# A change to a kernel

A Trainium2 kernel in Tile. Each change is traced through the code before it is run; then its result is given, and at the end why.

## The inputs

From the reference program:

~~~python
D_MODEL = 2048
BATCH = 1
SEQ = 512
DEPTH = 2
MIX = D_MODEL
D_MLA = MIX // 2
D_CONV = MIX - D_MLA
N_HEADS = 8
NOPE_DIM = 128
ROPE_DIM = 64
V_DIM = D_MLA // N_HEADS
QK_DIM = NOPE_DIM + ROPE_DIM
Q_LORA = 512
KV_LORA = 256
ROPE_THETA = 10000.0
Q_BLOCK = 128
CONV_K = 31
IN_COLS = Q_LORA + KV_LORA + ROPE_DIM + D_MLA + 2 * D_CONV + D_CONV
EPS = 1e-6
kernel_name = "hybrid_mla_conformer_conv_headgroups"
_drawn_inputs = setup_inputs
def setup_inputs(seed: int = 0) -> dict:
    key = jax.random.key(seed)
    ks = jax.random.split(key, 24)
    f32 = jnp.float32
    def w(k, shape, fan_in):
        return jax.random.normal(k, shape, f32) * (fan_in ** -0.5)
    def gain(k, shape):
        return 1.0 + 0.05 * jax.random.normal(k, shape, f32)
    def small(k, shape):
        return 0.02 * jax.random.normal(k, shape, f32)
    x = jax.random.normal(ks[0], (BATCH, SEQ, D_MODEL), f32)
    c = jax.random.normal(ks[1], (BATCH, D_MODEL), f32)
    offsets = jax.random.randint(ks[2], (BATCH, 1), 0, 1024, dtype=jnp.int32)
    positions = offsets + jnp.arange(SEQ, dtype=jnp.int32)[None, :]
    return {
        'x': x,
        'c': c,
        'positions': positions,
        'ada_w': w(ks[3], (DEPTH, D_MODEL, 3 * D_MODEL), D_MODEL),
        'ada_b': small(ks[4], (DEPTH, 3 * D_MODEL)),
        'norm_g': gain(ks[5], (DEPTH, D_MODEL)),
        'w_in': w(ks[6], (DEPTH, D_MODEL, IN_COLS), D_MODEL),
        'q_lat_g': gain(ks[7], (DEPTH, Q_LORA)),
        'w_q_up': w(ks[8], (DEPTH, Q_LORA, N_HEADS * QK_DIM), Q_LORA),
        'kv_lat_g': gain(ks[9], (DEPTH, KV_LORA)),
        'w_kv_up': w(ks[10], (DEPTH, KV_LORA, N_HEADS * (NOPE_DIM + V_DIM)), KV_LORA),
        'q_norm_g': gain(ks[11], (DEPTH, QK_DIM)),
        'k_norm_g': gain(ks[12], (DEPTH, QK_DIM)),
        'glu_b': small(ks[13], (DEPTH, 2 * D_CONV)),
        'dw_w': w(ks[14], (DEPTH, CONV_K, D_CONV), CONV_K),
        'dw_b': small(ks[15], (DEPTH, D_CONV)),
        'conv_ln_g': gain(ks[16], (DEPTH, D_CONV)),
        'conv_ln_b': small(ks[17], (DEPTH, D_CONV)),
        'w_pw': w(ks[18], (DEPTH, D_CONV, D_CONV), D_CONV),
        'b_pw': small(ks[19], (DEPTH, D_CONV)),
        'w_out': w(ks[20], (DEPTH, MIX, D_MODEL), MIX),
    }
def setup_inputs(seed=0):
    import zlib
    import numpy as np
    out = dict(_drawn_inputs(seed))
    spreads = {}
    factors = {'ada_b': 3.003,
     'q_lat_g': 8.0,
     'kv_lat_g': 4.418,
     'q_norm_g': 8.0,
     'k_norm_g': 8.0,
     'glu_b': 8.0,
     'dw_b': 6.359,
     'conv_ln_g': 3.281,
     'conv_ln_b': 8.0,
     'b_pw': 6.014}
    for name, (base, spread) in spreads.items():
        noise = np.random.default_rng([zlib.crc32(name.encode()), seed]).standard_normal(out[name].shape)
        drawn = base * np.exp(spread * noise) if base else spread * noise
        out[name] = __import__('jax').numpy.asarray(drawn.astype(out[name].dtype))
    for name, factor in factors.items():
        out[name] = (out[name] * factor).astype(out[name].dtype)
    return out
~~~

## The kernel

This version passes the check below.

~~~python
import math
from contextlib import ExitStack
import concourse.bass as bass
import concourse.tile as tile
from concourse import mybir
from concourse.masks import make_identity
from concourse._compat import with_exitstack
F32 = mybir.dt.float32
F32R = mybir.dt.float32r
I32 = mybir.dt.int32
AF = mybir.ActivationFunctionType
ALU = mybir.AluOpType
AX = mybir.AxisListType
P = 128
S = 512
D = 2048
KC = D // P
NT = S // P
DEPTH = 2
H = 8
DC = 1024
NCC = DC // P
CK = 31
EPS = 1e-6
QKD = 192
SCALE = 1.0 / math.sqrt(QKD)
MASKV = -(2.0 ** 100)
TWO_PI = 2.0 * math.pi
C1 = 6.28125
C2 = float.fromhex("0x1.fb4p-10")
C3 = TWO_PI - C1 - C2
MAGIC = 12582912.0
VOFF = {}
_o = 0
NA = 64
for _n, _w in (("ada_b", 48), ("norm_g", 16), ("qlg", 4), ("kvlg", 2), ("qng", 1), ("kng", 1), ("krg", 1),
               ("krs", 1), ("qrg", 1), ("qrs", 1),
               ("glu_v", 8), ("glu_g", 8), ("dw_b", 8), ("lng", 8), ("lnb", 8), ("bpw", 8), ("dw", 8 * CK)):
    VOFF[_n] = _o
    _o += _w
NV = _o
@with_exitstack
def hybrid_trunk(ctx, tc, xT, c, pos, invf, vec, adaT, w_s, w_t, w_kr, w_q, w_kv, w_pw, w_o, outT):
    nc = tc.nc
    V, A, T = nc.vector, nc.scalar, nc.tensor
    cp = ctx.enter_context(tc.tile_pool(name="cp", bufs=1))
    lp = ctx.enter_context(tc.tile_pool(name="lp", bufs=2))
    wp = ctx.enter_context(tc.tile_pool(name="wp", bufs=2))
    big = ctx.enter_context(tc.tile_pool(name="big", bufs=22))
    mid = ctx.enter_context(tc.tile_pool(name="mid", bufs=1))
    pp = ctx.enter_context(tc.tile_pool(name="pp", bufs=2, space=bass.MemoryType.PSUM))
    dp = ctx.enter_context(tc.tile_pool(name="dp", bufs=1, space=bass.MemoryType.DRAM))
    x1d = dp.tile([KC, P, S], F32, tag="x1d", name="x1d")
    cd = dp.tile([NCC // 2, P, 2, S], F32, tag="cd", name="cd")
    uid = [0]
    def nm(s):
        uid[0] += 1
        return f"{s}_{uid[0]}"
    def r4(n):
        return big.tile([P, 2, S], F32R, tag="r4", name=nm(n))
    def r4f(n):
        return big.tile([P, 2, S], F32, tag="r4", name=nm(n))
    def f2(n, tag="t", bufs=2, pool=None):
        if tag == "t":
            return tmp[0].tile([P, S], F32, tag=tag, bufs=tmp[1], name=nm(n))
        return (pool or mid).tile([P, S], F32, tag=tag, bufs=bufs, name=nm(n))
    tmp = [None, 0]
    def use_tmp(pool, bufs):
        tmp[0], tmp[1] = pool, bufs
    NM, NU = 13, 3
    WENG = SENG = nc.gpsimd
    AENG = V
    F0 = (1.5, .75, 1, 1.5, 1)
    F1 = (2, 1, 1, 2, 1)
    VBUD = 5.0
    NB = {'mm': 1, 'up': 2, 's': 2, 'pz': 2, 'cv': 1}
    def psum(tag, n):
        return pp.tile([P, S], F32, tag=tag, bufs=NB[tag], name=nm(n))
    WT = ['mm', 'up', 'up']
    wtn = [0]
    def wpsum(n):
        wtn[0] += 1
        return psum(WT[wtn[0] % len(WT)], n)
    def f(ap):
        return ap.bitcast(F32)
    def ms(n):
        return f2(n, "m", NM)
    phase = ExitStack()
    sp = phase.enter_context(tc.tile_pool(name="sp", bufs=1))
    use_tmp(sp, 3)
    ident = cp.tile([P, P], F32, tag="ident", name="ident")
    make_identity(nc, ident)
    ones = cp.tile([P, P], F32, tag="ones", name="ones")
    V.memset(ones, 1.0)
    identr = cp.tile([P, P], F32R, tag="identr", name="identr")
    A.copy(out=identr, in_=ident)
    maskf = f2("maskf")[:, 0:P]
    V.memset(maskf, 0.0)
    nc.gpsimd.affine_select(out=maskf, in_=maskf, compare_op=ALU.is_ge, fill=MASKV, base=0,
                            pattern=[[-1, P]], channel_multiplier=1)
    maskr = cp.tile([P, P], F32R, tag="maskr", name="maskr")
    A.copy(out=maskr, in_=maskf)
    halves = cp.tile([P, 2], F32, tag="halves", name="halves")
    V.memset(halves, 0.0)
    V.memset(halves[0:64, 0:1], 1.0)
    V.memset(halves[64:128, 1:2], 1.0)
    cosT = cp.tile([P, S], F32, tag="cosT", name="cosT")
    sinT = cp.tile([P, S], F32, tag="sinT", name="sinT")
    def rope_tables():
        posi = sp.tile([P, S], I32, tag="t", bufs=3, name="posi")
        nc.sync.dma_start(out=posi, in_=pos.partition_broadcast(P))
        iv = cp.tile([P, 1], F32, tag="iv", name="iv")
        nc.sync.dma_start(out=iv, in_=invf)
        ang, rd = f2("ang"), f2("rd")
        V.tensor_copy(out=ang, in_=posi)
        V.tensor_scalar(out=ang, in0=ang, scalar1=iv, scalar2=None, op0=ALU.mult)
        V.tensor_scalar(out=rd, in0=ang, scalar1=1.0 / TWO_PI, scalar2=MAGIC, op0=ALU.mult, op1=ALU.add)
        V.tensor_scalar(out=rd, in0=rd, scalar1=MAGIC, scalar2=None, op0=ALU.subtract)
        for cc in (C1, C2, C3):
            V.scalar_tensor_tensor(out=ang, in0=rd, scalar=-cc, in1=ang, op0=ALU.mult, op1=ALU.add)
        V.tensor_scalar(out=ang, in0=ang, scalar1=3.1415925, scalar2=-3.1415925, op0=ALU.min, op1=ALU.max)
        A.activation(out=sinT, in_=ang, func=AF.Sin)
        for p0 in (0, 64):
            V.tensor_scalar(out=sinT[p0:p0 + 32], in0=sinT[p0:p0 + 32], scalar1=-1.0, scalar2=None, op0=ALU.mult)
        V.tensor_scalar(out=rd, in0=ang, scalar1=-1.0, scalar2=None, op0=ALU.mult)
        V.tensor_max(out=rd, in0=rd, in1=ang)
        V.tensor_scalar(out=rd, in0=rd, scalar1=-1.0, scalar2=math.pi / 2, op0=ALU.mult, op1=ALU.add)
        A.activation(out=cosT, in_=rd, func=AF.Sin)
    def rsqrt_small(x, y, t):
        V.tensor_scalar(out=y.bitcast(I32), in0=x.bitcast(I32), scalar1=-0.5, scalar2=1597463007.0,
                        op0=ALU.mult, op1=ALU.add)
        cc = 1.0
        for it in range(3):
            if it == 0:
                V.tensor_mul(out=t, in0=y, in1=x)
            else:
                V.scalar_tensor_tensor(out=t, in0=y, scalar=cc, in1=x, op0=ALU.mult, op1=ALU.mult)
            V.tensor_mul(out=t, in0=t, in1=y)
            V.scalar_tensor_tensor(out=y, in0=t, scalar=-3.0, in1=y, op0=ALU.add, op1=ALU.mult)
            cc *= 0.25
        V.tensor_scalar(out=y, in0=y, scalar1=-0.125, scalar2=None, op0=ALU.mult)
    def token_sums(sq, rhs=None):
        ps = psum("pz", "st")
        rhs = ones[0:sq.shape[0], 0:1] if rhs is None else rhs
        w = rhs.shape[1]
        for i in range(NT):
            T.matmul(out=ps[:, i * w:(i + 1) * w], lhsT=sq[:, i * P:(i + 1) * P], rhs=rhs, start=True, stop=True)
        return ps[:, 0:NT] if w == 1 else ps[:, 0:NT * w].rearrange("p (i w) -> p i w", w=w)
    def token_bc(v):
        dg = f2("dg")
        dgv = dg.rearrange("p (i d) -> p i d", i=NT)
        V.tensor_mul(out=dgv, in0=ident.unsqueeze(1).to_broadcast([P, NT, P]),
                     in1=v.unsqueeze(2).to_broadcast([P, NT, P]))
        pb = psum("pz", "stb")
        for i in range(NT):
            T.matmul(out=pb[:, i * P:(i + 1) * P], lhsT=ones, rhs=dgv[:, i], start=True, stop=True)
        return pb
    def token_rsqrt_bc(sqsum, n, out):
        sm = lp.tile([P, 3, NT], F32, tag="sm", name=nm("sm"))
        V.tensor_scalar(out=sm[:, 0], in0=token_sums(sqsum), scalar1=1.0 / n, scalar2=EPS, op0=ALU.mult, op1=ALU.add)
        rsqrt_small(sm[:, 0], sm[:, 1], sm[:, 2])
        A.copy(out=out, in_=token_bc(sm[:, 1]))
    def load_w(src, a, b):
        raw = wp.tile([P, 1024], F32, tag="raw", bufs=3, name=nm("raw"))
        rawv = raw[:, :a * b].rearrange("p (a b) -> p a b", a=a)
        nc.sync.dma_start(out=rawv, in_=src)
        return rawv
    def split_w(rawv, eng):
        a, b = rawv.shape[1:]
        hi = wp.tile([P, 512], F32R, tag="hi", bufs=4, name=nm("hi"))
        lo = wp.tile([P, 512], F32R, tag="lo", bufs=4, name=nm("lo"))
        hiv = hi[:, :a * b].rearrange("p (a b) -> p a b", a=a)
        lov = lo[:, :a * b].rearrange("p (a b) -> p a b", a=a)
        A.copy(out=hiv, in_=rawv)
        i = eng.tensor_tensor(out=lov, in0=rawv, in1=f(hiv), op=ALU.subtract)
        if eng is nc.gpsimd:
            tc.keep_in_program_order(i)
        return hiv, lov
    def mm3(ps, whi, wlo, mhi, mlo, start, stop):
        T.matmul(out=ps, lhsT=whi, rhs=mhi, start=start, stop=False)
        T.matmul(out=ps, lhsT=whi, rhs=mlo, start=False, stop=False)
        T.matmul(out=ps, lhsT=wlo, rhs=mhi, start=False, stop=stop)
    def wtile(ps, src, mov, starts, eng):
        for k0 in starts:
            raw = load_w(src[:, k0:k0 + 8, :], 8, P)
            for q in (0, 4):
                hi, lo = split_w(raw[:, q:q + 4], eng)
                for k in range(4):
                    m = mov[k0 + q + k]
                    mm3(ps, hi[:, k], lo[:, k], m[:, 0], m[:, 1], k0 == starts[0] and q + k == 0,
                        k0 == starts[-1] and q + k == 7)
            yield
    bgq = []
    def bg(budget):
        while bgq and budget > 0:
            cost, fn = bgq.pop(0)
            fn()
            budget -= cost
    avec, lvec, mods = [], [None], []
    for l in range(DEPTH):
        t = lp.tile([P, NA], F32, tag="avec", name=nm("avec"))
        nc.sync.dma_start(out=t, in_=vec[l, :, 0:NA])
        avec.append(t)
        mods.append(lp.tile([P, 48], F32, tag="mod", name=nm("mod")))
    def vv(l, n, j=0, w=1):
        o = VOFF[n] + j
        return avec[l][:, o:o + w] if o < NA else lvec[0][:, o - NA:o - NA + w]
    class Gemv:
        def __init__(self, pool, bufs):
            self.pool, self.bufs = pool, bufs
            self.cb = pool.tile([P, D], F32, tag="cb", bufs=1, name=nm("cb"))
            nc.sync.dma_start(out=self.cb, in_=c.partition_broadcast(P))
            A.activation(out=self.cb, in_=self.cb, func=AF.Silu)
        def block(self, l, b):
            t = self.pool.tile([P, D], F32, tag="ada", bufs=self.bufs, name=nm("ada"))
            nc.sync.dma_start(out=t, in_=adaT[l, b])
            V.tensor_tensor_reduce(out=t, in0=t, in1=self.cb, scale=1.0, scalar=vv(l, "ada_b", b),
                                   op0=ALU.mult, op1=ALU.add, accum_out=mods[l][:, b:b + 1])
    def shift(l, j):
        return mods[l][:, j:j + 1]
    def gs(l, j):
        return mods[l][:, 16 + j:17 + j]
    def gate(l, j):
        return mods[l][:, 32 + j:33 + j]
    def make_gs(l, j, w=1):
        sl = mods[l][:, 16 + j:16 + j + w]
        V.scalar_tensor_tensor(out=sl, in0=sl, scalar=1.0, in1=vv(l, "norm_g", j, w), op0=ALU.add, op1=ALU.mult)
    def make_h(l, j, x, rstd):
        h = r4("h")
        V.tensor_mul(out=x, in0=x, in1=rstd)
        A.activation(out=x, in_=x, func=AF.Identity, bias=shift(l, j), scale=gs(l, j))
        A.copy(out=h[:, 0], in_=x)
        V.tensor_sub(out=h[:, 1], in0=x, in1=f(h[:, 0]))
        return h
    def square_sum(acc, x, j):
        if j == 0:
            A.activation(out=acc, in_=x, func=AF.Square)
        else:
            sq = f2("sq")
            A.activation(out=sq, in_=x, func=AF.Square)
            V.tensor_add(out=acc, in0=acc, in1=sq)
    def first_x():
        xs = []
        acc = ms("acc")
        for j in range(0, KC, 2):
            t = r4f("x")
            nc.sync.dma_start(out=t, in_=xT[j:j + 2].rearrange("k p t -> p k t"))
            for e in range(2):
                square_sum(acc, t[:, e], j + e)
                xs.append(t[:, e])
        return xs, acc
    def layer(l, xs, acc):
        last = l == DEPTH - 1
        lvec[0] = lp.tile([P, NV - NA], F32, tag="lvec", bufs=1, name=nm("lvec"))
        nc.sync.dma_start(out=lvec[0], in_=vec[l, :, NA:NV])
        vt = lambda n, j=0, w=1: vv(l, n, j, w)
        rstd = ms("rstd")
        token_rsqrt_bc(acc, D, rstd)
        tags = [t for t in ("up", "mm", "s", "pz", "cv") for _ in range(NB[t])]
        def chunk(tiles, src, hj, start, stop):
            raw = load_w(src, 8, P)
            for q in (0, 4):
                hi, lo = split_w(raw[:, q:q + 4], SENG)
                for n in range(4):
                    mm3(tiles[q + n], hi[:, n], lo[:, n], hj[:, 0], hj[:, 1], start, stop)
        def w_first(j):
            return w_s[l, j].rearrange("p (a b) -> p a b", a=8)
        h, part = [], [None] * H
        if l == 0:
            g = Gemv(sp, 3)
            def modulated(j):
                g.block(0, 16 + j)
                make_gs(0, j)
                g.block(0, j)
                h.append(make_h(0, j, xs[j], rstd))
            mg = [psum(t, "z") for t in tags]
            for j in range(8):
                modulated(j)
                chunk(mg, w_t[l, 0:H, :, j, :].rearrange("a p b -> p a b"), h[j], j == 0, j == 7)
            for n in range(H):
                part[n] = ms("part")
                (A.copy if n % 2 else V.tensor_copy)(out=part[n], in_=mg[n])
            first = [psum(t, "z") for t in tags]
            for j in range(8):
                modulated(j + 8)
                chunk(first, w_first(j), h[j], j == 0, False)
            for j in range(8, KC):
                chunk(first, w_first(j), h[j], False, j == KC - 1)
        else:
            first = [psum(t, "z") for t in tags]
            for j in range(KC):
                h.append(make_h(l, j, xs[j], rstd))
                chunk(first, w_first(j), h[j], j == 0, j == KC - 1)
        phase.close()
        ap = phase.enter_context(tc.tile_pool(name=f"ap{l}", bufs=1))
        use_tmp(ap, 2)
        sstat = lp.tile([P, 3, 2, NT], F32, tag="sstat", name=nm("sstat"))
        lat = []
        sacc = [f2("qss", "pr", 2, ap), f2("kvss", "pr", 2, ap)]
        for n in range(6):
            z = first[n]
            gcol = vt("qlg", n) if n < 4 else vt("kvlg", n - 4)
            t = r4("lat")
            A.activation(out=t[:, 0], in_=z, func=AF.Copy, scale=gcol)
            V.scalar_tensor_tensor(out=t[:, 1], in0=z, scalar=gcol, in1=f(t[:, 0]), op0=ALU.mult, op1=ALU.subtract)
            square_sum(sacc[n // 4], z, n % 4)
            lat.append(t)
        lat_q, lat_kv = lat[:4], lat[4:]
        mout = [None] * H
        u_tiles = [None] * NCC
        glub = lp.tile([P, 8], F32, tag="glub", name=nm("glub"))
        V.tensor_scalar(out=glub, in0=vt("glu_g", 0, 8), scalar1=0.5, scalar2=None, op0=ALU.mult)
        def mg_tile(j):
            z = psum("mm", "mg")
            yield from wtile(z, w_t[l, j], h, (0, 8) if part[j] is None else (8,), WENG)
            if part[j] is not None:
                V.tensor_add(out=part[j], in0=z, in1=part[j])
                z = part[j]
            m = part[j] if part[j] is not None else ms("mg")
            th = f2("mth")
            A.activation(out=th, in_=z, func=AF.Tanh, scale=0.5)
            V.scalar_tensor_tensor(out=m, in0=th, scalar=1.0, in1=z, op0=ALU.add, op1=ALU.mult)
            mout[j] = m
        def glu_gate(j, zg):
            u = mid.tile([P, S + CK - 1], F32, tag="u", bufs=NU, name=nm("u"))
            V.memset(u[:, 0:CK - 1], 0.0)
            A.activation(out=u[:, CK - 1:], in_=zg, func=AF.Tanh, scale=0.5, bias=glub[:, j:j + 1])
            V.tensor_scalar(out=u[:, CK - 1:], in0=u[:, CK - 1:], scalar1=0.5, scalar2=0.5, op0=ALU.mult, op1=ALU.add)
            u_tiles[j] = u
        def glu_val(j, zv):
            u = u_tiles[j]
            V.scalar_tensor_tensor(out=u[:, CK - 1:], in0=zv, scalar=vt("glu_v", j), in1=u[:, CK - 1:],
                                   op0=ALU.add, op1=ALU.mult)
        csum = ms("csum")
        def conv_ops(j):
            u = u_tiles[j]
            box = []
            def tap(k):
                w = vt("dw", j * CK + k)
                if k == 0:
                    box.append(psum("cv", "cv"))
                    V.tensor_scalar(out=box[0], in0=u[:, 0:S], scalar1=w, scalar2=vt("dw_b", j),
                                    op0=ALU.mult, op1=ALU.add)
                else:
                    if k == CK - 1:
                        box.append(mid.tile([P, S], F32, tag="co", bufs=1, name=nm("co")))
                    V.scalar_tensor_tensor(out=box[-1], in0=u[:, k:k + S], scalar=w, in1=box[0],
                                           op0=ALU.mult, op1=ALU.add)
            def end():
                o = box[1]
                nc.sync.dma_start(out=cd[j // 2, :, j % 2], in_=o)
                if j == 0:
                    A.copy(out=csum, in_=o)
                else:
                    V.tensor_add(out=csum, in0=csum, in1=o)
            bgq.extend((0.6, lambda k=k: tap(k)) for k in range(CK))
            bgq.append((0.6, end))
        def conv_tile(j):
            for fn, is_gate in ((glu_gate, 1), (glu_val, 0)):
                z = psum("mm", "z")
                yield from wtile(z, w_t[l, 8 + 2 * (j - 1) + is_gate], h, (0, 8), WENG)
                fn(j, z)
            conv_ops(j)
        glu_gate(0, first[7])
        glu_val(0, first[6])
        conv_ops(0)
        def filler():
            for j in range(H):
                yield from mg_tile(j)
                if 2 <= j:
                    yield from conv_tile(j - 1)
            yield from conv_tile(7)
        filling = filler()
        due = [0]
        def fill(n):
            due[0] += n
            while due[0] >= 1:
                due[0] -= 1
                if next(filling, 0) is None:
                    bg(VBUD)
        FA, FB, FC, FD, FE = F0 if l == 0 else F1
        kz = psum("mm", "kz")
        for k0 in (0, 8):
            raw = load_w(w_kr[l, :, k0:k0 + 8, :], 8, 64)
            for q in (0, 4):
                cb = wp.tile([P, 4, P], F32R, tag="hi", bufs=4, name=nm("krw"))
                A.copy(out=cb[:, :, 0:64], in_=raw[:, q:q + 4])
                V.tensor_sub(out=cb[:, :, 64:128], in0=raw[:, q:q + 4], in1=f(cb[:, :, 0:64]))
                for k in range(4):
                    kk = k0 + q + k
                    if kk:
                        T.matmul(out=kz[0:64], lhsT=cb[:, k, 0:64], rhs=h[kk][:, 1], start=False, stop=False)
                    T.matmul(out=kz, lhsT=cb[:, k, :], rhs=h[kk][:, 0], start=kk == 0, stop=kk == KC - 1)
                    if kk == 0:
                        T.matmul(out=kz[0:64], lhsT=cb[:, k, 0:64], rhs=h[kk][:, 1], start=False, stop=False)
        fill(FA)
        rlat = lp.tile([P, 2, NT], F32, tag="rlat", name=nm("rlat"))
        rlat2 = lp.tile([P, 2, NT], F32, tag="rlat2", name=nm("rlat2"))
        for q, n in ((0, 512), (1, 256)):
            V.tensor_scalar(out=sstat[:, 0, q], in0=token_sums(sacc[q]), scalar1=1.0 / n, scalar2=EPS,
                            op0=ALU.mult, op1=ALU.add)
        rsqrt_small(sstat[:, 0], rlat, sstat[:, 2])
        V.tensor_mul(out=rlat2, in0=rlat, in1=rlat)
        V.tensor_mul(out=sstat[:, 1, 1], in0=sstat[:, 0, 1], in1=rlat[:, 1])
        def rotate(x, n, g, gs, out):
            sw = f2("sw")
            for p0 in range(0, n, 64):
                A.copy(out=sw[p0:p0 + 32], in_=x[p0 + 32:p0 + 64])
                A.copy(out=sw[p0 + 32:p0 + 64], in_=x[p0:p0 + 32])
            V.scalar_tensor_tensor(out=out[0:n], in0=x[0:n], scalar=g[0:n], in1=cosT[0:n], op0=ALU.mult, op1=ALU.mult)
            V.scalar_tensor_tensor(out=sw[0:n], in0=sw[0:n], scalar=gs[0:n], in1=sinT[0:n], op0=ALU.mult, op1=ALU.mult)
            V.tensor_add(out=out[0:n], in0=out[0:n], in1=sw[0:n])
        krs = lp.tile([P, NT], F32, tag="krs", name=nm("krs"))
        RK = ap.tile([P, 2, S], F32R, tag="RK", name=nm("RK"))
        k1, k2 = f2("k1"), f2("k2")
        A.copy(out=k2[0:64], in_=kz[64:128])
        V.tensor_add(out=k1[0:64], in0=kz[0:64], in1=k2[0:64])
        ksq = f2("ksq")
        A.activation(out=ksq[0:64], in_=k1[0:64], func=AF.Square)
        V.tensor_copy(out=krs, in_=token_sums(ksq[0:64]))
        kr = f2("kr", "kfb", 2, ap)
        rotate(k1, 64, vt("krg"), vt("krs"), kr)
        V.tensor_mul(out=kr[0:64], in0=token_bc(sstat[:, 1, 1])[0:64], in1=kr[0:64])
        for p0 in (0, 64):
            A.copy(out=RK[p0:p0 + 64, 0], in_=kr[0:64])
            V.tensor_sub(out=RK[p0:p0 + 64, 1], in0=kr[0:64], in1=f(RK[0:64, 0]))
        def split_evac(z, g, tag, n):
            t = ap.tile([P, 2, S], F32R, tag=tag, bufs=2, name=nm(n))
            A.activation(out=t[:, 0], in_=z, func=AF.Copy, scale=g)
            V.scalar_tensor_tensor(out=t[:, 1], in0=z, scalar=g, in1=f(t[:, 0]), op0=ALU.mult, op1=ALU.subtract)
            return t
        def up_pair(p):
            pst = lp.tile([P, 5, NT, 4], F32, tag="pst", name=nm("pst"))
            qst, kst, ms_, y, t = (pst[:, q] for q in range(5))
            def square_stat(z, dst, rows=slice(0, P)):
                sq = f2("sq")
                A.activation(out=sq[rows], in_=z[rows], func=AF.Square)
                return sq
            raw = load_w(w_kv[l, p], 8, P)
            hi, lo = split_w(raw[:, 0:4], AENG)
            KT = []
            for e in range(2):
                z = psum("up", "kz")
                for k in range(2):
                    n = 2 * e + k
                    mm3(z, hi[:, n], lo[:, n], lat_kv[k][:, 0], lat_kv[k][:, 1], k == 0, k == 1)
                KT.append(split_evac(z, vt("kng"), "KT", "KT"))
                sq = f2("sq")
                A.activation(out=sq, in_=z, func=AF.Square)
                V.tensor_copy(out=kst[:, :, e], in_=token_sums(sq))
            fill(FB)
            raw_n = load_w(w_q[l, p, :, 0:8], 8, P)
            raw_r = load_w(w_q[l, p, :, 8:12], 4, P)
            QT = []
            for e in range(3):
                hi, lo = split_w(raw_n[:, 4 * e:4 * e + 4] if e < 2 else raw_r, AENG)
                z = psum("up", "qz")
                for k in range(4):
                    mm3(z, hi[:, k], lo[:, k], lat_q[k][:, 0], lat_q[k][:, 1], k == 0, k == 3)
                sq = f2("sq")
                A.activation(out=sq, in_=z, func=AF.Square)
                if e < 2:
                    QT.append(split_evac(z, vt("qng"), "QT", "QT"))
                    V.tensor_copy(out=qst[:, :, e], in_=token_sums(sq))
                else:
                    V.tensor_copy(out=qst[:, :, 2:4], in_=token_sums(sq, halves))
                    qr = f2("qr")
                    rotate(z, P, vt("qrg"), vt("qrs"), qr)
                    R = []
                    for e2 in range(2):
                        r = ap.tile([P, S], F32R, tag="R", bufs=2, name=nm("R"))
                        a, b = (slice(64 * e2, 64 * e2 + 64), slice(64 - 64 * e2, 128 - 64 * e2))
                        A.copy(out=r[a], in_=qr[a])
                        V.tensor_sub(out=r[b], in0=qr[a], in1=f(r[a]))
                        R.append(r)
                fill(FB)
            raw = load_w(w_kv[l, p, :, 4:8], 4, P)
            hi, lo = split_w(raw, AENG)
            vt4 = [mid.tile([P, 2, 256], F32R, tag="m", bufs=NM, name=nm("v")) for _ in range(4)]
            vhv = [vt4[i // 2][:, i % 2] for i in range(NT)]
            vlv = [vt4[2 + i // 2][:, i % 2] for i in range(NT)]
            for i in range(NT):
                tk = slice(i * P, (i + 1) * P)
                z = psum("up", "vz")[:, 0:256]
                for k in range(2):
                    wh, wl = (a[:, 2 * k:2 * k + 2].rearrange("p e d -> p (e d)") for a in (hi, lo))
                    T.matmul(out=z, lhsT=lat_kv[k][:, 0, tk], rhs=wh, start=k == 0, stop=False)
                    T.matmul(out=z, lhsT=lat_kv[k][:, 1, tk], rhs=wh, start=False, stop=False)
                    T.matmul(out=z, lhsT=lat_kv[k][:, 0, tk], rhs=wl, start=False, stop=k == 1)
                A.activation(out=vhv[i], in_=z, func=AF.Copy, scale=rlat[:, 1, i:i + 1])
                V.scalar_tensor_tensor(out=vlv[i], in0=z, scalar=rlat[:, 1, i:i + 1], in1=f(vhv[i]),
                                       op0=ALU.mult, op1=ALU.subtract)
            b2 = lambda a: a.unsqueeze(2).to_broadcast([P, NT, 2])
            V.tensor_add(out=ms_[:, :, 0:2], in0=qst[:, :, 0:2], in1=qst[:, :, 2:4])
            V.tensor_mul(out=ms_[:, :, 0:2], in0=ms_[:, :, 0:2], in1=b2(rlat2[:, 0]))
            V.tensor_mul(out=ms_[:, :, 2:4], in0=kst[:, :, 0:2], in1=b2(rlat2[:, 1]))
            V.tensor_add(out=ms_[:, :, 2:4], in0=ms_[:, :, 2:4], in1=b2(krs))
            V.tensor_scalar(out=ms_, in0=ms_, scalar1=1.0 / QKD, scalar2=EPS, op0=ALU.mult, op1=ALU.add)
            rsqrt_small(ms_, y, t)
            V.scalar_tensor_tensor(out=t[:, :, 0:2], in0=y[:, :, 0:2], scalar=SCALE, in1=b2(rlat[:, 0]),
                                   op0=ALU.mult, op1=ALU.mult)
            V.tensor_mul(out=t[:, :, 2:4], in0=y[:, :, 2:4], in1=b2(rlat[:, 1]))
            return KT, QT, R, vhv, vlv, t
        def key_factor(sc, e):
            kf = f2("kf", "kfb", 2, ap)
            A.copy(out=kf, in_=token_bc(sc[:, :, 2 + e]))
            return kf
        def attend(e, KT, QT, R, kf, sc):
            pt = ap.tile([P, 2, 2, 5 * P], F32R, tag="pt", name=nm("pt"))
            sm = lp.tile([P, 4, NT], F32, tag="smx", name=nm("smx"))
            rh = slice(64 * e, 64 * e + 64)
            for i in range(NT):
                n = (i + 1) * P
                tk = slice(i * P, n)
                z = psum("s", "sc")
                T.matmul(out=z[:, :n], lhsT=QT[:, 0, tk], rhs=KT[:, 0, :n], start=True, stop=False)
                T.matmul(out=z[:, :n], lhsT=QT[:, 1, tk], rhs=KT[:, 0, :n], start=False, stop=False)
                T.matmul(out=z[:, :n], lhsT=QT[:, 0, tk], rhs=KT[:, 1, :n], start=False, stop=False)
                T.matmul(out=z[:, tk], lhsT=identr, rhs=maskr, start=False, stop=False)
                T.matmul(out=z[:, :n], lhsT=R[:, tk], rhs=RK[:, 0, :n], start=False, stop=False)
                T.matmul(out=z[:, :n], lhsT=R[rh, tk], rhs=RK[rh, 1, :n], start=False, stop=True)
                mx, nb, sums, rec = (sm[:, q, i:i + 1] for q in range(4))
                scl = sc[:, i, e:e + 1]
                pr = f2("pr", "pr", 2, ap)
                V.tensor_tensor_reduce(out=pr[:, :n], in0=z[:, :n], in1=kf[:, :n], scale=1.0, scalar=-3.4e38,
                                       op0=ALU.mult, op1=ALU.max, accum_out=mx)
                V.tensor_scalar(out=nb, in0=mx, scalar1=scl, scalar2=-1.0, op0=ALU.mult, op1=ALU.mult)
                A.activation(out=pr[:, :n], in_=pr[:, :n], func=AF.Exp, scale=scl, bias=nb, accum_out=sums)
                V.reciprocal(out=rec, in_=sums)
                V.tensor_scalar(out=pr[:, :n], in0=pr[:, :n], scalar1=rec, scalar2=None, op0=ALU.mult)
                z2 = psum("pz", "pz")
                order = {0: [0], 1: [0, 1], 2: [0, 1, 2], 3: [0, 1, 3, 2]}[i]
                for s_, b in enumerate(order):
                    T.transpose(out=z2[:, s_ * P:(s_ + 1) * P], in_=pr[:, b * P:(b + 1) * P], identity=ident)
                z2v = z2.rearrange("p (b q) -> p b q", b=NT)
                def evac(s0, ns, dsts):
                    A.copy(out=dsts(0), in_=z2v[:, s0:s0 + ns])
                    V.tensor_sub(out=dsts(1), in0=z2v[:, s0:s0 + ns], in1=f(dsts(0)))
                if i == 0:
                    evac(0, 1, lambda q: pt[:, q, 0:1, 0:P])
                else:
                    flat = lambda q: pt[:, q].rearrange("p r c -> p (r c)")
                    o0, o1 = i * P, 640 + (i - 1) * P
                    evac(0, 2, lambda q: pair_ap(flat(q), o0, o1 - o0))
                    if i == 2:
                        evac(2, 1, lambda q: pt[:, q, 1:2, 3 * P:4 * P])
                    if i == 3:
                        evac(2, 2, lambda q: pair_ap(flat(q), 4 * P, 640))
            return pt
        def values(hd, pt, vhv, vlv):
            e = hd % 2
            z = psum("up", "pv")
            for b in range(NT):
                mov = {0: (0, 0), 1: (1, 0), 2: (1, 3 * P), 3: (0, 4 * P)}[b]
                nq = (NT - b) * P
                o = z[:, b * P:S]
                ph = pt[:, 0, mov[0], mov[1]:mov[1] + nq]
                pl = pt[:, 1, mov[0], mov[1]:mov[1] + nq]
                es = slice(e * P, (e + 1) * P)
                T.matmul(out=o, lhsT=vhv[b][:, es], rhs=ph, start=b == 0, stop=False)
                T.matmul(out=o, lhsT=vhv[b][:, es], rhs=pl, start=False, stop=False)
                T.matmul(out=o, lhsT=vlv[b][:, es], rhs=ph, start=False, stop=b == NT - 1)
            m = mout[hd]
            V.scalar_tensor_tensor(out=m, in0=z, scalar=0.5, in1=m, op0=ALU.mult, op1=ALU.mult)
        def pair_ap(flat, off, step):
            a = flat[:, off:off + P]
            return bass.AP(a.tensor, a.offset, [list(a.ap[0]), [step, 2], [1, P]])
        for p in range(H // 2):
            KT, QT, R, vhv, vlv, sc = up_pair(p)
            fill(FC)
            for e in range(2):
                kf = key_factor(sc, e)
                pt = attend(e, KT[e], QT[e], R[e], kf, sc)
                fill(FD)
                values(2 * p + e, pt, vhv, vlv)
                fill(FE)
        fill(100)
        todo = [(l, 32 + j) for j in range(KC)]
        if not last:
            todo += [(l + 1, b) for b in range(32)]
        phase.close()
        bp = phase.enter_context(tc.tile_pool(name=f"bp{l}", bufs=1))
        use_tmp(bp, 2)
        mean, vacc, crs = ms("mean"), ms("vacc"), ms("crs")
        ctile = []
        def ln_mean():
            V.tensor_scalar(out=csum, in0=csum, scalar1=1.0 / DC, scalar2=None, op0=ALU.mult)
            pm = psum("pz", "pm")
            T.matmul(out=pm, lhsT=ones, rhs=csum, start=True, stop=True)
            A.copy(out=mean, in_=pm)
        def ln_center(j):
            if j % 2 == 0:
                t = bp.tile([P, 2, S], F32, tag="c", bufs=4, name=nm("c"))
                nc.sync.dma_start(out=t, in_=cd[j // 2])
                ctile.extend((t[:, 0], t[:, 1]))
            V.tensor_sub(out=ctile[j], in0=ctile[j], in1=mean)
            square_sum(vacc, ctile[j], j)
        def ln_silu(j):
            V.tensor_mul(out=ctile[j], in0=ctile[j], in1=crs)
            A.activation(out=ctile[j], in_=ctile[j], func=AF.Silu, scale=vt("lng", j), bias=vt("lnb", j))
        bgq.append((2.0, ln_mean))
        for j in range(NCC):
            bgq.append((1.2, lambda j=j: ln_center(j)))
        bgq.append((3.0, lambda: token_rsqrt_bc(vacc, DC, crs)))
        for j in range(NCC):
            bgq.append((0.8, lambda j=j: ln_silu(j)))
        g = Gemv(bp, 1)
        GC = 1
        cg = []
        for j in range(NCC):
            for _ in range(GC):
                g.block(*todo.pop(0))
            z = wpsum("cg")
            for _ in wtile(z, w_t[l, 22 + j], h, (0, 8), WENG):
                bg(VBUD)
            if j % 2 == 0:
                t = r4f("cg")
            A.activation(out=t[:, j % 2], in_=z, func=AF.Silu)
            cg.append(t[:, j % 2])
        bg(1e9)
        u2 = []
        for j in range(NCC):
            t = r4("u2")
            A.copy(out=t[:, 0], in_=ctile[j])
            V.tensor_sub(out=t[:, 1], in0=ctile[j], in1=f(t[:, 0]))
            u2.append(t)
        def cat_split(src):
            t = r4("cat")
            A.copy(out=t[:, 0], in_=src)
            V.tensor_sub(out=t[:, 1], in0=src, in1=f(t[:, 0]))
            return t
        ccat = []
        for j in range(NCC):
            for _ in range(2):
                if todo:
                    g.block(*todo.pop(0))
            z = wpsum("pw")
            for _ in wtile(z, w_pw[l, j], u2, (0,), V):
                pass
            y = f2("y")
            V.scalar_tensor_tensor(out=y, in0=z, scalar=vt("bpw", j), in1=cg[j], op0=ALU.add, op1=ALU.mult)
            ccat.append(cat_split(y))
        cat = [cat_split(mout[j]) for j in range(H)] + ccat
        nxs = []
        nacc = None if last else ms("nacc")
        for j in range(KC):
            for _ in range(2):
                if todo:
                    g.block(*todo.pop(0))
            z = wpsum("wo")
            for _ in wtile(z, w_o[l, j], cat, (8, 0), V):
                pass
            xr = f2("xr", "xr", 2, bp)
            nc.sync.dma_start(out=xr, in_=xT[j] if l == 0 else x1d[j])
            if last:
                t = xr
            elif j < 12:
                if j % 2 == 0:
                    tp = r4f("x1")
                t = tp[:, j % 2]
            else:
                t = ms("x1")
            V.scalar_tensor_tensor(out=t, in0=z, scalar=gate(l, j), in1=xr, op0=ALU.mult, op1=ALU.add)
            nc.sync.dma_start(out=outT[j] if last else x1d[j], in_=t)
            if not last:
                nxs.append(t)
                square_sum(nacc, t, j)
        if not last:
            make_gs(l + 1, 0, 16)
        return nxs, nacc
    xs, acc = first_x()
    rope_tables()
    for l in range(DEPTH):
        xs, acc = layer(l, xs, acc)
    phase.close()
_INS = ["xT", "c", "pos", "invf", "vec", "adaT", "w_s", "w_t", "w_kr", "w_q", "w_kv", "w_pw", "w_o"]
def layout(x, c, positions, ada_w, ada_b, norm_g, w_in, q_lat_g, w_q_up, kv_lat_g, w_kv_up, q_norm_g, k_norm_g,
           glu_b, dw_w, dw_b, conv_ln_g, conv_ln_b, w_pw, b_pw, w_out):
    import numpy as np
    L = DEPTH
    a = {}
    a["xT"] = x[0].T.reshape(KC, P, S)
    a["c"] = c[0]
    a["pos"] = positions[0]
    invf = (1.0 / (np.float32(10000.0) ** (np.arange(0, 64, 2, dtype=np.float32) / np.float32(64)))).astype(np.float32)
    a["invf"] = np.tile(invf, 4).reshape(P, 1)
    col = lambda v: v.reshape(L, -1, P).transpose(0, 2, 1)
    kr, qr = k_norm_g[:, P:], q_norm_g[:, P:]
    dup = lambda v: np.concatenate([v, v], axis=1)
    swap = lambda v: np.concatenate([v[:, 32:], v[:, :32]], axis=1)
    a["vec"] = np.concatenate([
        col(ada_b), col(norm_g), col(q_lat_g), col(kv_lat_g), col(q_norm_g[:, :P]), col(k_norm_g[:, :P]), col(dup(kr)),
        col(dup(swap(kr))), col(dup(qr)), col(dup(swap(qr))),
        col(glu_b[:, :DC]), col(glu_b[:, DC:]), col(dw_b), col(conv_ln_g), col(conv_ln_b), col(b_pw),
        dw_w.reshape(L, CK, NCC, P).transpose(0, 3, 2, 1).reshape(L, P, NCC * CK)], axis=2)
    a["adaT"] = ada_w.transpose(0, 2, 1).reshape(L, 48, P, D)
    q, kv, kr, mg, val, gt, cgt = np.split(w_in, [512, 768, 832, 1856, 2880, 3904], axis=2)
    rows = lambda w: w.reshape(L, -1, P, w.shape[2])
    a["w_s"] = np.concatenate([rows(q), rows(kv), rows(val)[..., :P], rows(gt)[..., :P]], axis=3)
    tiles = lambda w: w.reshape(L, -1, P, w.shape[2] // P, P).transpose(0, 3, 2, 1, 4)
    vg = np.stack([tiles(val), tiles(gt)], axis=2).reshape(L, 16, P, KC, P)
    a["w_t"] = np.concatenate([tiles(mg), vg[:, 2:], tiles(cgt)], axis=1)
    a["w_kr"] = rows(kr).transpose(0, 2, 1, 3)
    w = w_q_up.reshape(L, 4, P, 4, 2, QKD).transpose(0, 3, 2, 4, 1, 5)
    rope = w[..., P:].transpose(0, 1, 2, 4, 3, 5).reshape(L, 4, P, 1, 4, P)
    a["w_q"] = np.concatenate([w[..., :P], rope], axis=3).reshape(L, 4, P, 12, P)
    w = w_kv_up.reshape(L, 2, P, 4, 2, 2, P)
    kv_k, kv_v = w[..., 0, :].transpose(0, 3, 2, 4, 1, 5), w[..., 1, :].transpose(0, 3, 2, 1, 4, 5)
    a["w_kv"] = np.concatenate([kv_k, kv_v], axis=3).reshape(L, 4, P, 8, P)
    a["w_pw"] = tiles(w_pw)
    a["w_o"] = tiles(w_out)
    return {n: np.ascontiguousarray(a[n]) for n in _INS}
def kernel(**inputs):
    import numpy as np
    import concourse.bacc as bacc
    from concourse.bass_utils import run_bass_kernel_spmd
    nc = bacc.Bacc("TRN2", target_bir_lowering=False, num_devices=1)
    lay = layout(**{k: np.asarray(v) for k, v in inputs.items()})
    arrays, args = {}, []
    for n in _INS:
        arrays[f"in_{n}_dram"] = lay[n]
        args.append(nc.dram_tensor(f"in_{n}_dram", lay[n].shape, mybir.dt.from_np(lay[n].dtype), kind="ExternalInput").ap())
    out = nc.dram_tensor("out_0_dram", (KC, P, S), F32, kind="ExternalOutput").ap()
    with tile.TileContext(nc) as tc:
        hybrid_trunk(tc, *args, out)
    r = run_bass_kernel_spmd(nc, [arrays], core_ids=[0])
    got = r.results[0]["out_0_dram"]
    return np.ascontiguousarray(got.reshape(D, S).T).reshape(1, S, D)
~~~

## The check

Each version is built for the chip and then run in the instruction-level simulator with its race detector on. The run must end, and the outputs must be finite and agree with the reference within bounds. A version can fail by a data race, a semaphore race, a deadlock, NaN or inf, wrong values, a read of memory that it has not written, or a refusal by the build. The simulator fills memory that was never written with NaN and refuses most reads of bytes that still belong to an earlier tile. Tile gives a tile its slot at its first write; tiles of one tag take their slots in the order in which the code first writes them, while other ready work may be reordered; a deadlock over slots is found when the kernel is built. The race detector takes semaphore waits and drains, with what follows from them, as order. Queue order serves between TensorE's matmuls and transposes, except in the row-tile case below; on another engine it does not order a compute instruction's write after an earlier compute instruction's read, whatever the distance. It also counts as data races, when nothing orders them, two engines on one PSUM bank and 32-partition quadrant, reads included; two matmuls from different row tiles of one tiling mode into one bank and quadrant; and two Pool instructions in which different Q7 cores both read or both write the same 16 partitions, the cores being counted from each operand's start partition. A wait on an engine's compute instruction covers its earlier compute instructions. Most reads of SBUF or PSUM bytes last written under another tensor's name are refused, padding included.

## Change 1, to the kernel above

~~~diff
--- before.py
+++ after.py
@@ -51,6 +51,7 @@
     pp = ctx.enter_context(tc.tile_pool(name="pp", bufs=2, space=bass.MemoryType.PSUM))
     dp = ctx.enter_context(tc.tile_pool(name="dp", bufs=1, space=bass.MemoryType.DRAM))
     x1d = dp.tile([KC, P, S], F32, tag="x1d", name="x1d")
+    kfd = dp.tile([DEPTH * 4, 2 * NT, P], F32, tag="kfd", name="kfd")
     cd = dp.tile([NCC // 2, P, 2, S], F32, tag="cd", name="cd")
     uid = [0]
     def nm(s):
@@ -67,12 +68,15 @@
     tmp = [None, 0]
     def use_tmp(pool, bufs):
         tmp[0], tmp[1] = pool, bufs
-    NM, NU = 13, 3
+    NM, NU = 13, 2
     WENG = SENG = nc.gpsimd
     AENG = V
-    F0 = (1.5, .75, 1, 1.5, 1)
-    F1 = (2, 1, 1, 2, 1)
-    VBUD = 5.0
+    F0 = (3, 1.5, 2, 3, 2)
+    F1 = (4, 2, 2, 4, 2)
+    FOLD = nc.gpsimd
+    MR, GS, GB, GC = 0.67, 12, 2, (1, 1, 1.6)
+    KFB = 1
+    VBUD = 2.5
     NB = {'mm': 1, 'up': 2, 's': 2, 'pz': 2, 'cv': 1}
     def psum(tag, n):
         return pp.tile([P, S], F32, tag=tag, bufs=NB[tag], name=nm(n))
@@ -189,7 +193,7 @@
                     m = mov[k0 + q + k]
                     mm3(ps, hi[:, k], lo[:, k], m[:, 0], m[:, 1], k0 == starts[0] and q + k == 0,
                         k0 == starts[-1] and q + k == 7)
-            yield
+                yield
     bgq = []
     def bg(budget):
         while bgq and budget > 0:
@@ -281,16 +285,25 @@
                 part[n] = ms("part")
                 (A.copy if n % 2 else V.tensor_copy)(out=part[n], in_=mg[n])
             first = [psum(t, "z") for t in tags]
-            for j in range(8):
-                modulated(j + 8)
-                chunk(first, w_first(j), h[j], j == 0, False)
-            for j in range(8, KC):
-                chunk(first, w_first(j), h[j], False, j == KC - 1)
+            m = 8.0
+            for j in range(KC):
+                m = min(m + MR, KC)
+                while len(h) < int(m):
+                    modulated(len(h))
+                if m == KC:
+                    for _ in range(2):
+                        if todo and len(todo) > 64 - GS:
+                            g.block(*todo.pop(0))
+                chunk(first, w_first(j), h[j], j == 0, j == KC - 1)
         else:
             first = [psum(t, "z") for t in tags]
             for j in range(KC):
                 h.append(make_h(l, j, xs[j], rstd))
+                if j >= 2 and todo:
+                    gemv[0].block(*todo.pop(0))
                 chunk(first, w_first(j), h[j], j == 0, j == KC - 1)
+        while last and todo:
+            gemv[0].block(*todo.pop(0))
         phase.close()
         ap = phase.enter_context(tc.tile_pool(name=f"ap{l}", bufs=1))
         use_tmp(ap, 2)
@@ -322,6 +335,8 @@
             V.scalar_tensor_tensor(out=m, in0=th, scalar=1.0, in1=z, op0=ALU.add, op1=ALU.mult)
             mout[j] = m
         def glu_gate(j, zg):
+            while j - done[0] >= NU:
+                bg(0.1)
             u = mid.tile([P, S + CK - 1], F32, tag="u", bufs=NU, name=nm("u"))
             V.memset(u[:, 0:CK - 1], 0.0)
             A.activation(out=u[:, CK - 1:], in_=zg, func=AF.Tanh, scale=0.5, bias=glub[:, j:j + 1])
@@ -332,6 +347,7 @@
             V.scalar_tensor_tensor(out=u[:, CK - 1:], in0=zv, scalar=vt("glu_v", j), in1=u[:, CK - 1:],
                                    op0=ALU.add, op1=ALU.mult)
         csum = ms("csum")
+        done = [0]
         def conv_ops(j):
             u = u_tiles[j]
             box = []
@@ -347,6 +363,7 @@
                     V.scalar_tensor_tensor(out=box[-1], in0=u[:, k:k + S], scalar=w, in1=box[0],
                                            op0=ALU.mult, op1=ALU.add)
             def end():
+                done[0] += 1
                 o = box[1]
                 nc.sync.dma_start(out=cd[j // 2, :, j % 2], in_=o)
                 if j == 0:
@@ -393,6 +410,9 @@
                     T.matmul(out=kz, lhsT=cb[:, k, :], rhs=h[kk][:, 0], start=kk == 0, stop=kk == KC - 1)
                     if kk == 0:
                         T.matmul(out=kz[0:64], lhsT=cb[:, k, 0:64], rhs=h[kk][:, 1], start=False, stop=False)
+        k1, k2 = f2("k1"), f2("k2")
+        A.copy(out=k2[0:64], in_=kz[64:128])
+        V.tensor_add(out=k1[0:64], in0=kz[0:64], in1=k2[0:64])
         fill(FA)
         rlat = lp.tile([P, 2, NT], F32, tag="rlat", name=nm("rlat"))
         rlat2 = lp.tile([P, 2, NT], F32, tag="rlat2", name=nm("rlat2"))
@@ -412,13 +432,10 @@
             V.tensor_add(out=out[0:n], in0=out[0:n], in1=sw[0:n])
         krs = lp.tile([P, NT], F32, tag="krs", name=nm("krs"))
         RK = ap.tile([P, 2, S], F32R, tag="RK", name=nm("RK"))
-        k1, k2 = f2("k1"), f2("k2")
-        A.copy(out=k2[0:64], in_=kz[64:128])
-        V.tensor_add(out=k1[0:64], in0=kz[0:64], in1=k2[0:64])
         ksq = f2("ksq")
         A.activation(out=ksq[0:64], in_=k1[0:64], func=AF.Square)
         V.tensor_copy(out=krs, in_=token_sums(ksq[0:64]))
-        kr = f2("kr", "kfb", 2, ap)
+        kr = f2("kr", "pr", 2, ap)
         rotate(k1, 64, vt("krg"), vt("krs"), kr)
         V.tensor_mul(out=kr[0:64], in0=token_bc(sstat[:, 1, 1])[0:64], in1=kr[0:64])
         for p0 in (0, 64):
@@ -430,12 +447,24 @@
             V.scalar_tensor_tensor(out=t[:, 1], in0=z, scalar=g, in1=f(t[:, 0]), op0=ALU.mult, op1=ALU.subtract)
             return t
         def up_pair(p):
-            pst = lp.tile([P, 5, NT, 4], F32, tag="pst", name=nm("pst"))
-            qst, kst, ms_, y, t = (pst[:, q] for q in range(5))
-            def square_stat(z, dst, rows=slice(0, P)):
-                sq = f2("sq")
-                A.activation(out=sq[rows], in_=z[rows], func=AF.Square)
-                return sq
+            pst = lp.tile([P, 3, NT, 4], F32, tag="pst", name=nm("pst"))
+            ms_, y, t = (pst[:, q] for q in range(3))
+            b2 = lambda a: a.unsqueeze(2).to_broadcast([P, NT, 2])
+            fold = {}
+            def square(z, key, e):
+                if key not in fold:
+                    fold[key] = [ap.tile([P, S], F32, tag="fold", bufs=2, name=nm("fold")) for _ in range(2)]
+                t, t2 = fold[key]
+                if e == 2:
+                    A.activation(out=t2, in_=z, func=AF.Square)
+                else:
+                    for o, i in ((t, e), (t2, 1 - e)):
+                        A.activation(out=o[64 * e:64 * e + 64], in_=z[64 * i:64 * i + 64], func=AF.Square)
+                if e:
+                    FOLD.tensor_add(out=t, in0=t, in1=t2)
+                if (key, e) in (("k", 1), ("q", 2)):
+                    c0, q = (2, 1) if key == "k" else (0, 0)
+                    V.tensor_mul(out=ms_[:, :, c0:c0 + 2], in0=token_sums(t, halves), in1=b2(rlat2[:, q]))
             raw = load_w(w_kv[l, p], 8, P)
             hi, lo = split_w(raw[:, 0:4], AENG)
             KT = []
@@ -445,9 +474,7 @@
                     n = 2 * e + k
                     mm3(z, hi[:, n], lo[:, n], lat_kv[k][:, 0], lat_kv[k][:, 1], k == 0, k == 1)
                 KT.append(split_evac(z, vt("kng"), "KT", "KT"))
-                sq = f2("sq")
-                A.activation(out=sq, in_=z, func=AF.Square)
-                V.tensor_copy(out=kst[:, :, e], in_=token_sums(sq))
+                square(z, "k", e)
             fill(FB)
             raw_n = load_w(w_q[l, p, :, 0:8], 8, P)
             raw_r = load_w(w_q[l, p, :, 8:12], 4, P)
@@ -457,13 +484,10 @@
                 z = psum("up", "qz")
                 for k in range(4):
                     mm3(z, hi[:, k], lo[:, k], lat_q[k][:, 0], lat_q[k][:, 1], k == 0, k == 3)
-                sq = f2("sq")
-                A.activation(out=sq, in_=z, func=AF.Square)
+                square(z, "q", e)
                 if e < 2:
                     QT.append(split_evac(z, vt("qng"), "QT", "QT"))
-                    V.tensor_copy(out=qst[:, :, e], in_=token_sums(sq))
                 else:
-                    V.tensor_copy(out=qst[:, :, 2:4], in_=token_sums(sq, halves))
                     qr = f2("qr")
                     rotate(z, P, vt("qrg"), vt("qrs"), qr)
                     R = []
@@ -490,21 +514,22 @@
                 A.activation(out=vhv[i], in_=z, func=AF.Copy, scale=rlat[:, 1, i:i + 1])
                 V.scalar_tensor_tensor(out=vlv[i], in0=z, scalar=rlat[:, 1, i:i + 1], in1=f(vhv[i]),
                                        op0=ALU.mult, op1=ALU.subtract)
-            b2 = lambda a: a.unsqueeze(2).to_broadcast([P, NT, 2])
-            V.tensor_add(out=ms_[:, :, 0:2], in0=qst[:, :, 0:2], in1=qst[:, :, 2:4])
-            V.tensor_mul(out=ms_[:, :, 0:2], in0=ms_[:, :, 0:2], in1=b2(rlat2[:, 0]))
-            V.tensor_mul(out=ms_[:, :, 2:4], in0=kst[:, :, 0:2], in1=b2(rlat2[:, 1]))
             V.tensor_add(out=ms_[:, :, 2:4], in0=ms_[:, :, 2:4], in1=b2(krs))
             V.tensor_scalar(out=ms_, in0=ms_, scalar1=1.0 / QKD, scalar2=EPS, op0=ALU.mult, op1=ALU.add)
             rsqrt_small(ms_, y, t)
             V.scalar_tensor_tensor(out=t[:, :, 0:2], in0=y[:, :, 0:2], scalar=SCALE, in1=b2(rlat[:, 0]),
                                    op0=ALU.mult, op1=ALU.mult)
-            V.tensor_mul(out=t[:, :, 2:4], in0=y[:, :, 2:4], in1=b2(rlat[:, 1]))
-            return KT, QT, R, vhv, vlv, t
-        def key_factor(sc, e):
-            kf = f2("kf", "kfb", 2, ap)
-            A.copy(out=kf, in_=token_bc(sc[:, :, 2 + e]))
-            return kf
+            kft = lp.tile([P, 2, NT], F32, tag="kft", name=nm("kft"))
+            V.tensor_mul(out=kft, in0=y[:, :, 2:4].rearrange("p i e -> p e i"),
+                         in1=rlat[:, 1].unsqueeze(1).to_broadcast([P, 2, NT]))
+            kp = psum("pz", "kp")
+            T.transpose(out=kp[0:2 * NT, 0:P], in_=kft.rearrange("p e i -> p (e i)"), identity=ident)
+            kfs = f2("kfs")[0:2 * NT, 0:P]
+            V.tensor_copy(out=kfs, in_=kp[0:2 * NT, 0:P])
+            nc.sync.dma_start(out=kfd[l * 4 + p], in_=kfs)
+            kf = ap.tile([P, 2, S], F32, tag="kf", bufs=KFB, name=nm("kf"))
+            nc.sync.dma_start(out=kf, in_=kfd[l * 4 + p].rearrange("(e i) t -> e (i t)", e=2).partition_broadcast(P))
+            return KT, QT, R, vhv, vlv, t, kf
         def attend(e, KT, QT, R, kf, sc):
             pt = ap.tile([P, 2, 2, 5 * P], F32R, tag="pt", name=nm("pt"))
             sm = lp.tile([P, 4, NT], F32, tag="smx", name=nm("smx"))
@@ -566,18 +591,14 @@
             a = flat[:, off:off + P]
             return bass.AP(a.tensor, a.offset, [list(a.ap[0]), [step, 2], [1, P]])
         for p in range(H // 2):
-            KT, QT, R, vhv, vlv, sc = up_pair(p)
+            KT, QT, R, vhv, vlv, sc, kf = up_pair(p)
             fill(FC)
             for e in range(2):
-                kf = key_factor(sc, e)
-                pt = attend(e, KT[e], QT[e], R[e], kf, sc)
+                pt = attend(e, KT[e], QT[e], R[e], kf[:, e], sc)
                 fill(FD)
                 values(2 * p + e, pt, vhv, vlv)
                 fill(FE)
         fill(100)
-        todo = [(l, 32 + j) for j in range(KC)]
-        if not last:
-            todo += [(l + 1, b) for b in range(32)]
         phase.close()
         bp = phase.enter_context(tc.tile_pool(name=f"bp{l}", bufs=1))
         use_tmp(bp, 2)
@@ -604,12 +625,16 @@
         bgq.append((3.0, lambda: token_rsqrt_bc(vacc, DC, crs)))
         for j in range(NCC):
             bgq.append((0.8, lambda j=j: ln_silu(j)))
-        g = Gemv(bp, 1)
-        GC = 1
+        if not last:
+            gemv.append(Gemv(bp, GB))
+        def more(n):
+            owed[0] += 0 if last else n
+            while owed[0] >= 1 and len(todo) > KC:
+                gemv[0].block(*todo.pop(0))
+                owed[0] -= 1
         cg = []
         for j in range(NCC):
-            for _ in range(GC):
-                g.block(*todo.pop(0))
+            more(GC[0])
             z = wpsum("cg")
             for _ in wtile(z, w_t[l, 22 + j], h, (0, 8), WENG):
                 bg(VBUD)
@@ -631,9 +656,7 @@
             return t
         ccat = []
         for j in range(NCC):
-            for _ in range(2):
-                if todo:
-                    g.block(*todo.pop(0))
+            more(GC[1])
             z = wpsum("pw")
             for _ in wtile(z, w_pw[l, j], u2, (0,), V):
                 pass
@@ -644,9 +667,7 @@
         nxs = []
         nacc = None if last else ms("nacc")
         for j in range(KC):
-            for _ in range(2):
-                if todo:
-                    g.block(*todo.pop(0))
+            more(GC[2])
             z = wpsum("wo")
             for _ in wtile(z, w_o[l, j], cat, (8, 0), V):
                 pass
@@ -668,6 +689,8 @@
         if not last:
             make_gs(l + 1, 0, 16)
         return nxs, nacc
+    todo = [(0, 32 + j) for j in range(KC)] + [(1, j) for j in range(48)]
+    gemv, owed = [], [0]
     xs, acc = first_x()
     rope_tables()
     for l in range(DEPTH):
~~~

### Trace

1. Hunks in order.
- `kfd` is a new DRAM tile [8, 8, 128] in `dp`.
- NU goes 3→2. F0/F1 are doubled and VBUD halved. FOLD, MR, GS, GB and KFB are new, and GC becomes a tuple.
- `wtile` yields per half chunk (q).
- The layer-0 opening loop is paced by `m`, with spare gemv blocks. Layer 1 runs gemv blocks from `gemv[0]`.
- `glu_gate` drains `bgq` until `done` allows a `u` slot.
- The k1/k2 evacuation of `kz` moves above `fill(FA)`. `kr` takes tag "pr".
- `up_pair`: `pst` shrinks to 3 planes, and `fold` tiles with `square` replace the separate sums. The key factor goes transpose → `kfs` → `kfd` → `kf`.
- The `todo` list becomes global; `more()` paces it.

2. Opening loop, layer 0. m starts at 8 and gains 0.67. At j=0, m=8.67 and `h` keeps 8 entries. At j=1, m=9.34 and h[8] is made. At j=7, m=13.36. At j=11, 8+8.04 is capped to 16 and `int(m)` is 16. `h[j]` always exists when `chunk` reads it. For j=11..15 two blocks run each, with `len(todo) > 52` true throughout (64 down to 54), so 10 blocks are done. `start` is j==0 and `stop` is j==15, as before in effect.

3. Do the modulation columns arrive before their readers? `todo` begins with (0,32..47), 10 done. In layer 0 `more` offers 8+8+25.6=41.6, against 54−16=38 allowed. The 6 remaining layer-0 gates finish in the cg loop, before `gate(l, j)`. The next 32 are (1,0..31), finishing at wo j=13 (1.6·14=22.4≥22). `make_gs(l + 1, 0, 16)` follows the loop, so its inputs are written. Layer 1 then does 14 blocks at j=2..15, and `while last and todo` does the last 2. All come before `phase.close()`, so bp0, which holds `cb` and "ada", is still open. In layer 1 `owed` is about 3.6, but `len(todo) > KC` is false, so no block touches the closed pool.

4. Python scope: does `layer` assign `todo`? Its old assignments are deleted and only `pop` remains, so the outer list is read; it is defined before the first `layer` call. `done = [0]` stands before `glu_gate(0, ...)`. `g` is used only where l==0 sets it.

5. Can `while j - done[0] >= NU: bg(0.1)` spin for ever? For j=2 it needs done≥1, and conv 0 was queued by `conv_ops(0)`. For j=7 it needs done≥6, with convs 0..6 queued. Each `bg(0.1)` pops one FIFO entry, so it ends, and the old `u` has no reader left to be issued.

6. Half-chunk yields hold one "raw" slot across a yield. Worst point: filler raw, `raw_n` and `raw_r` make 3 of 3. The filler splits its second half before loading again, so it never holds two. hi/lo are consumed before each yield. The "mm" bank is held mid-accumulation by the filler alone; `kz` is now evacuated before `fill(FA)`, and cg comes after `fill(100)`. Totals are 72 yields in layer 0 (16+56) and 88 in layer 1 (32+56), so `fill(100)` exhausts it.

7. Is `mout[hd]` set before `values`? Layer 0: values(0) comes after 3+6+2+3=14 steps, mg 0 needing 2. values(3) is at 37, mg 3 ending at 16; values(7) at 73, mg 7 ending at 56. Layer 1: values(0) at 18 against 4, values(7) at 90 against 72. Each is set.

8. Tag "t", 2 slots: does k1, live over `fill(FA)`, lock it? In layer 0 the third step finishes mg 0 and writes `mth`. k2 is released by the add, so `mth` takes that slot and frees it. Slots come from the free pool, and the earlier k2, k1, ksq, sw sequence, where sw reads k1 with two slots, already needs that. Later pairs are k1+ksq and k1+sw. `kr` in "pr" follows the last read of both `sacc` tiles.

9. `square`, keys. e=0 writes t[0:64] from z[0:64] and t2[0:64] from z[64:128]. e=1 writes t[64:128] from z[64:128] and t2[64:128] from z[0:64]. After t+=t2, rows 0–63 hold head 0 and rows 64–127 head 1, which `halves` separates. All 128 rows of both are written before the Pool add. Queries repeat this, then e=2 puts the rope squares (already 64 rows per head) in t2 and adds again. The product with `b2(rlat2[:, q])` gives [P,4,2] into ms_ columns 2:4 or 0:2, so all four are written before `rsqrt_small`. The Pool operands are SBUF, fp32, all from partition 0. ACT's overwrite of t2 after the Pool read is a tracked dependency. The two "fold" slots pass from k to q after the k matmuls, which are issued earlier.

10. Key factor. `kft` [P,2,4] transposes to kp[8,128], row e·4+i. ident is fp32 as is the output, K=128. DVE copies kp to `kfs`, since DMA has no PSUM route (the Trainium skill's PSUM page). The DMA fills kfd[l*4+p], [8,128]. The read "(e i) t -> e (i t)" gives [2,512], broadcast to [P,2,512], matching `kf`. The DMA page says two DMAs in one queue are not ordered; `kfd` is a pool tile like `cd`, so the read gets a semaphore wait on the write. `attend` uses `kf[:, e]` and `sc[:, i, e:e+1]`; t columns 2:4 are no longer read. One `kf` slot suffices: the next pair's DMA comes after both attends.

11. Space in bytes, with 32-byte padding.
- cp: 6208.
- lp: 128+512+384+1248+192+64·4+384+128+64=3296.
- wp: 12288+8192+8192=28672.
- big: 90112.
- mid: 26624+4352+2048=33024.
- These sum to 161312.
- ap: pr 4096, t 4096, RK 4096, KT 8192, QT 8192, R 4096, pt 10240, fold 4096, kf 4096, total 51200.

The peak is 212512, against about 212,800, leaving about 300 bytes. It fits by this count. bp0 is 49152 (ada doubled) and sp 38912, both smaller.

12. Tag "m" stays at 8+csum+4=13. r4 stays at 16 h + 6 lat=22; each x pair frees as its h tiles appear.

13. Weighing: no ordering, value or slot fault was found. The riskiest new access is the `kf` read of `kfd`, closed by Tile's tracking of the shared DRAM tile. The thinnest margin is the ap phase at about 300 bytes, so a build refusal is the main residual risk. The forecast is a pass.

Verdict before the run: it passes the check (chance of passing: 83 in 100).

### Result

The version passed the check.

## Why change 1 passed

A near version deadlocked:

~~~text
DeadlockException: Deadlock detected!
Tile lvec_1263_6962 (needed by I-6963, InstDMACopy from kernel.py::259) is waiting for a slot of tag 'lvec' of pool 'lp' (bufs=1); all of that tag's slots are held by lvec_32_193.
Tile mg_264_1391 (needed by I-1398, InstMatmult from kernel.py::184) is waiting for a slot of tag 'mm' of pool 'pp' (bufs=1); all of that tag's slots are held by kz_257_1342.
Tile hi_305_1590 (needed by I-1592, InstTensorCopy from kernel.py::178) is waiting for a slot of tag 'hi' of pool 'wp' (bufs=4); all of that tag's slots are held by hi_266_1394, hi_269_1416, hi_274_1444, hi_301_1565.
[cut]
~~~

From that version to this one:

~~~diff
--- before.py
+++ after.py
@@ -411,4 +411,7 @@
                     if kk == 0:
                         T.matmul(out=kz[0:64], lhsT=cb[:, k, 0:64], rhs=h[kk][:, 1], start=False, stop=False)
+        k1, k2 = f2("k1"), f2("k2")
+        A.copy(out=k2[0:64], in_=kz[64:128])
+        V.tensor_add(out=k1[0:64], in0=kz[0:64], in1=k2[0:64])
         fill(FA)
         rlat = lp.tile([P, 2, NT], F32, tag="rlat", name=nm("rlat"))
@@ -430,7 +433,4 @@
         krs = lp.tile([P, NT], F32, tag="krs", name=nm("krs"))
         RK = ap.tile([P, 2, S], F32R, tag="RK", name=nm("RK"))
-        k1, k2 = f2("k1"), f2("k2")
-        A.copy(out=k2[0:64], in_=kz[64:128])
-        V.tensor_add(out=k1[0:64], in0=kz[0:64], in1=k2[0:64])
         ksq = f2("ksq")
         A.activation(out=ksq[0:64], in_=k1[0:64], func=AF.Square)
~~~

The risk lay in the single "mm" bank. `kz` holds it until the copy into `k2` and the add into `k1` have read it. This version places both before `fill(FA)`, so `kz` is released before any filler tile asks for the bank.

The near version placed them after it. With FA=3 in layer 0 and one `yield` per half chunk, the fill issues both halves of mg 0, then its `mth`, then the first half of mg 1. The message shows `mg_264_1391` waiting for 'mm', held by `kz_257_1342`, and three early 'hi' tiles held, which fits those three half chunks.

The closing link is cut from the message but is likely tag "t". There `mth` is first written ahead of `k1` and `k2` in code order; `mth` needs mg's sum, mg needs the bank, and the bank needs `k1` and `k2`. The deciding rule, that tiles of one tag are first written in code order, comes from the stated check; the held bank comes from the message.

The earlier passing kernel had the late reads too. It was protected by `fill(FA)` taking one step at 1.5 or two at 2, stopping at the `yield` before `mth`.

On a chip. No chip run of this version is shown, and a pass in the simulator leaves that open.

The trace in hindsight. Steps 6 and 8 decided it: `kz` "is now evacuated before `fill(FA)`", and the third step writes `mth` into the slot that k2 frees. Step 13 ranked the `kf` read as riskiest; the near run points to the `kz` move instead. No step's conclusion is false, but step 7 counts yields: `mout[j]` is set one step after its tile's last yield, so mg 0 needs 3 steps rather than 2, as step 8 implies; every margin there still holds. The recounts agree: 10 spare blocks, 41.6 offered against 38 allowed, 72 and 88 yields, 212512 bytes with about 300 left. The pass settles that the ap phase fits and that the checker accepts the `kfd` write and read as ordered. Step 10 rested on Tile tracking the DRAM tile, which no printed line shows but which Tile's described dependency tracking supports.

To carry over. When a filler is cut into finer steps or given a larger budget, count which tiles it now first writes before the pending readers of a one-slot PSUM tile, and check that those readers' own output tiles do not queue behind them in a shared tag.
